# A change to a kernel

A Trainium2 kernel in Tile. Each change is traced through the code before it is run; then its result is given, and at the end why.

## The inputs

From the reference program:

~~~python
D_MODEL = 1024
BATCH = 1
SEQ = 1024
DEPTH = 2
N_EVEN = (DEPTH + 1) // 2
N_ODD = DEPTH // 2
ALPHA = (2.0 * DEPTH) ** 0.25
BETA = (8.0 * DEPTH) ** -0.25
LN_EPS = 1e-5
CONV_DIM = D_MODEL // 2
CONV_WIDTH = 31
SGU_DIM = D_MODEL // 2
SGU_GROUPS = 4
SGU_GROUP_DIM = SGU_DIM // SGU_GROUPS
CHUNK = 128
AB_IN = 2 * CONV_DIM + 2 * SGU_DIM
AB_MIX = CONV_DIM + SGU_DIM
RWKV_HEAD = 64
RWKV_HEADS = D_MODEL // RWKV_HEAD
DECAY_LORA = 64
AAA_LORA = 64
GATE_LORA = 128
GN_EPS = 64e-5
FFN_HIDDEN = -(-8 * D_MODEL // (3 * 256)) * 256
kernel_name = 'hybrid_conv_sgu_rwkv7_deepnorm'
~~~

The reference program's inputs, by name, type and shape:

~~~text
x: float32 [1, 1024, 1024]
ab_w_in: float32 [1, 1024, 2048]
ab_b_in: float32 [1, 2048]
conv_w: float32 [1, 31, 1, 512]
conv_b: float32 [1, 512]
conv_norm_g: float32 [1, 512]
conv_norm_b: float32 [1, 512]
sgu_norm_g: float32 [1, 512]
sgu_norm_b: float32 [1, 512]
sgu_w: float32 [1, 4, 128, 128]
sgu_b: float32 [1, 4, 128]
ab_w_out: float32 [1, 1024, 1024]
ab_b_out: float32 [1, 1024]
rwkv_mu: float32 [1, 6, 1024]
rwkv_w_rkv: float32 [1, 3, 1024, 1024]
rwkv_w0: float32 [1, 1024]
rwkv_w_w1: float32 [1, 1024, 64]
rwkv_w_w2: float32 [1, 64, 1024]
rwkv_a0: float32 [1, 1024]
rwkv_a_w1: float32 [1, 1024, 64]
rwkv_a_w2: float32 [1, 64, 1024]
rwkv_g_w1: float32 [1, 1024, 128]
rwkv_g_w2: float32 [1, 128, 1024]
rwkv_k_k: float32 [1, 1024]
rwkv_k_a: float32 [1, 1024]
rwkv_r_k: float32 [1, 16, 64]
rwkv_ln_g: float32 [1, 1024]
rwkv_ln_b: float32 [1, 1024]
rwkv_w_out: float32 [1, 1024, 1024]
ffn_w_in: float32 [2, 1024, 5632]
ffn_w_out: float32 [2, 2816, 1024]
ln_mix_g: float32 [2, 1024]
ln_mix_b: float32 [2, 1024]
ln_ffn_g: float32 [2, 1024]
ln_ffn_b: float32 [2, 1024]
~~~

## The kernel

This version passes the check below. Parts that the changes do not touch are left out, as marked.

~~~python
from contextlib import ExitStack
import math
import concourse.bass as bass
import concourse.tile as tile
from concourse import mybir
from concourse.masks import make_identity
F32 = mybir.dt.float32
F32R = mybir.dt.float32r
F16 = mybir.dt.float16
U8 = mybir.dt.uint8
U32 = mybir.dt.uint32
AF = mybir.ActivationFunctionType
# ... lines 13 to 15 left out
P = 128
D = 1024
T = 1024
KT = 8
TH = 512
HID = 2816
NHT = HID // P
TAPS = 31
# ... lines 24 to 26 left out
CDEC = math.exp(-0.5)
NH = 16
COLS = [("b_in", 12), ("conv_w", 4 * TAPS), ("conv_b", 4), ("cn_g", 4), ("cn_b", 4),
        ("mu", 48), ("w0", 8), ("a0", 8), ("k_k", 8), ("k_a", 8), ("r_k", 8),
        ("mix0_g", 8), ("mix0_b", 8), ("ffn0_g", 8), ("ffn0_b", 8), ("mix1_g", 8), ("mix1_b", 8)]
COFF = {}
_o = 0
for _n, _c in COLS:
    COFF[_n] = _o
    _o += _c
NCOLS = _o
ROWS = ["ab_b_out", "mix0_g", "mix0_b", "ffn0_g", "ffn0_b", "mix1_g", "mix1_b", "ffn1_g", "ffn1_b",
        "rln_g", "rln_b"]
HROWS = ["b_v", "sn_g", "sn_b", "sgu_b"]
class Ctx:
    pass
def f(ap):
    return ap.bitcast(F32)
SLOT = 1056
N_ARENA, N_W, N_RAW, N_T = 32, 8, 3, 6
# ... lines 47 to 57 stand in the diff
    c = Ctx()
    c.tc, c.nc = tc, nc
    with ExitStack() as es:
        setup(c, es, cols, rows, hrows)
        dram = es.enter_context(tc.tile_pool(name="dram", bufs=1, space=DRAM))
        xres = dram.tile([T, D], F32, name="xres")
        scr = {n: dram.tile([8, P, 8, P], F32, name=f"scr_{n}") for n in ("R", "K", "KN", "KA", "SW")}
        scrv = dram.tile([T, D], F32, name="scr_v")
        scry = dram.tile([T, D], F32, name="scr_y")
        def show(n, tiles):
            if dbg is not None and n in dbg:
                for i, a in enumerate(tiles):
                    nc.sync.dma_start(dbg[n][i * P:(i + 1) * P, :], a)
        xs, acc = phase_a(c, xT, xtok, w_ab, w_abv, w_abo, sguw)
        show("a", acc)
        x1 = ffn(c, 0, xs, acc, f_in, f_out, "ffn0", fp32_out=True, spill=xres)
        if dbg is not None and "b" in dbg:
            nc.sync.dma_start(dbg["b"], xres)
        ghid = phase_c(c, x1, scr, scrv, w_r, w_k, w_v, l_w1, l_a1, l_g1, l_w2, l_a2)
        if dbg is not None and "R" in dbg:
            for n in scr:
                nc.sync.dma_start(dbg[n], scr[n])
            nc.sync.dma_start(dbg["V"], scrv)
        phase_d(c, scr, scrv, scry, ghid, l_g2)
        if dbg is not None and "Y" in dbg:
            nc.sync.dma_start(dbg["Y"], scry)
        xs, acc = phase_e(c, scry, xres, w_o)
        show("e", acc)
        ffn(c, 1, xs, acc, f_in, f_out, "ffn1", final=out)
def setup(c, es, cols, rows, hrows):
    nc, tc = c.nc, c.tc
    const = es.enter_context(tc.tile_pool(name="const", bufs=1))
    c.pool = es.enter_context(tc.tile_pool(name="arena", bufs=1))
    c.psum = es.enter_context(tc.tile_pool(name="psum", bufs=1, space=PSUM))
    c.const = const
    colt = const.tile([P, NCOLS], F32, name="colt")
    nc.sync.dma_start(colt, cols)
    c.col = lambda n, i=0: colt[:, COFF[n] + i:COFF[n] + i + 1]
    c.colr = lambda n, i, k: colt[:, COFF[n] + i:COFF[n] + i + k]
    c.row = lambda n: rows[ROWS.index(n):ROWS.index(n) + 1, :]
    c.hrow = lambda n: hrows[HROWS.index(n):HROWS.index(n) + 1, :]
    c.ident = const.tile([P, P], F32, name="ident")
    make_identity(nc, c.ident)
    c.mhalf = const.tile([P, 64], F32, name="mhalf")
    nc.vector.memset(c.mhalf, -0.5)
def big(c, name, dtype=F32, cols=1024):
    t = c.pool.tile([P, SLOT * 4 // mybir.dt.size(dtype)], dtype, name=name, tag="big", bufs=N_ARENA)
    return t[:, 0:cols]
def tmp(c, name, dtype=F32):
    return c.pool.tile([P, 512], dtype, name=name, tag="t", bufs=N_T)
def small(c, shape, name, tag, bufs=4):
    return c.pool.tile(shape, F32, name=name, tag=tag, bufs=bufs)
def bank(c, which, name, shape=None, dtype=F32):
    return c.psum.tile(shape or [P, 512], dtype, name=name, tag="ps" + which,
                       bufs=dict(a=NB_A, b=NB_B, c=NB_C)[which])
def bcast_row(c, row_ap, n, name):
    t = c.pool.tile([P, 1024], F32, name=name, tag="row", bufs=2)
    c.nc.sync.dma_start(t[:, 0:n], row_ap[:, 0:n].to_broadcast([P, n]))
    return t
def raw_load(c, src, n=1024):
# ... lines 118 to 120 left out
def load_unit(c, src, arena=False, lo_eng=None):
    nc = c.nc
    raw = raw_load(c, src)
    if arena:
        hi, lo = big(c, "whi", F32R), big(c, "wlo", F32R)
    else:
        hi = c.pool.tile([P, 1024], F32R, name="whi", tag="w", bufs=N_W)
        lo = c.pool.tile([P, 1024], F32R, name="wlo", tag="w", bufs=N_W)
    nc.scalar.copy(hi, raw)
    (lo_eng or nc.vector).tensor_tensor(lo, raw, f(hi), op=ALU.subtract)
    return hi, lo
def split(c, hi, lo, src, on_act=True, eng=None):
    nc = c.nc
    if on_act:
        nc.scalar.copy(hi, src)
    else:
        nc.vector.tensor_copy(hi, src)
    return (eng or nc.vector).tensor_tensor(lo, src, f(hi), op=ALU.subtract)
def pace(c, ins):
    c.tc.add_manual_dep(ins.ins, c.last_mm.ins.name, mybir.DependencyInfo(
        mybir.DependencyClass.NoSync, mybir.DependencyReason.SCHED_ONLY), reason="pace")
    return ins
def act_half(c, name):
    r = []
    for q in range(4):
        hi = big(c, f"{name}h", F32R).rearrange("p (k t) -> p k t", k=2)
        lo = big(c, f"{name}l", F32R).rearrange("p (k t) -> p k t", k=2)
        r.append((hi, lo))
    return r
def mm3(c, ps, lhs, rhs, start, stop, ls, rs):
    nc = c.nc
    (ah, al), (bh, bl) = lhs, rhs
    nc.tensor.matmul(ps, ls(ah), rs(bh), start=start, stop=False)
    nc.tensor.matmul(ps, ls(ah), rs(bl), start=False, stop=False)
    c.last_mm = nc.tensor.matmul(ps, ls(al), rs(bh), start=False, stop=stop)
def proj_T(c, ps, unit, xs, m=P):
    for k in range(KT):
        mm3(c, ps, unit, xs[k // 2], k == 0, k == KT - 1, lambda w: w[:, k * m:(k + 1) * m],
            lambda a: a[:, k % 2, 0:TH])
# ... lines 160 to 163 left out
def norm(c, dst, src, n):
# ... lines 165 to 173 left out
    r = small(c, [P, 1], "rstd", "rstd")
    nc.gpsimd.tensor_tensor(r, ve, c.mhalf[:, 0:1], op=ALU.pow)
    nb = small(c, [P, 1], "nb", "nb")
    nc.vector.scalar_tensor_tensor(nb, mv[:, 0:1], -1.0, r, op0=ALU.mult, op1=ALU.mult)
    nc.scalar.activation(dst, src, AF.Identity, bias=nb, scale=r)
def ln_to_T(c, acc, tt, gname, g_row, b_row, dest, fp32_out=False):
    nc = c.nc
    norm(c, acc, acc, D)
    h, col = tt // 4, (tt % 4) * P
    for q in range(2):
        pt = bank(c, "b", "pt", [P, 4, P])
        for j in range(4):
            nc.tensor.transpose(pt[:, j, :], acc[:, (q * 4 + j) * P:(q * 4 + j + 1) * P], c.ident)
        if not fp32_out:
            tm = tmp(c, "lntmp").rearrange("p (j t) -> p j t", j=4)
        for j in range(4):
            k = q * 4 + j
            d = dest[h][k // 2][:, k % 2, col:col + P] if fp32_out else tm[:, j, :]
            if j % 2 == 0:
                nc.vector.tensor_scalar(d, pt[:, j, :], c.col(gname + "_g", k), c.col(gname + "_b", k),
                                        op0=ALU.mult, op1=ALU.add)
            else:
                nc.scalar.activation(d, pt[:, j, :], AF.Identity, bias=c.col(gname + "_b", k),
                                     scale=c.col(gname + "_g", k))
        if not fp32_out:
            for e in range(2):
                hi, lo = dest[h][q * 2 + e]
                split(c, hi[:, :, col:col + P], lo[:, :, col:col + P], tm[:, 2 * e:2 * e + 2, :])
    nc.gpsimd.tensor_tensor(acc, acc, g_row, op=ALU.mult)
    nc.gpsimd.tensor_tensor(acc, acc, b_row, op=ALU.add)
def ln_rows(c, name):
    return bcast_row(c, c.row(name + "_g"), D, "g_row"), bcast_row(c, c.row(name + "_b"), D, "b_row")
def phase_a(c, xT, xtok, w_ab, w_abv, w_abo, sguw):
    nc = c.nc
    xs = []
    def load_x(h):
        xh = act_half(c, "x")
        for q in range(4):
            raw = raw_load(c, xT[h, :, q * 1024:(q + 1) * 1024])
            rv = raw.rearrange("p (k t) -> p k t", k=2)
            split(c, xh[q][0], xh[q][1], rv)
        xs.append(xh)
    yin = [None] * 4
    consts = {}
    def load_consts():
        ca, cb, cc = big(c, "ca"), big(c, "cb"), big(c, "cc")
        for d, n in ((ca[:, 0:512], "b_v"), (ca[:, 512:], "sn_g"), (cb[:, 0:512], "sn_b"), (cb[:, 512:], "sgu_b")):
            nc.sync.dma_start(d, c.hrow(n).to_broadcast([P, 512]))
            consts[n] = d
        wsT = cc[:, 0:512].rearrange("p (g t) -> p g t", g=4)
        nc.sync.dma_start(wsT, sguw)
        nc.gpsimd.affine_select(wsT, wsT, pattern=[[0, 4], [1, P]], compare_op=ALU.is_ge, fill=0.0, base=0,
                                channel_multiplier=-1)
        consts["wsT"] = wsT
        bo = big(c, "bo_row")
# ... lines 229 to 269 stand in the diff
            nc.vector.tensor_tensor(v, p, consts["b_v"], op=ALU.add)
            nc.scalar.activation(v, v, AF.Gelu_apprx_tanh)
            norm(c, v, v, 512)
            nc.gpsimd.tensor_tensor(v, v, consts["sn_g"], op=ALU.mult)
            nc.gpsimd.tensor_tensor(v, v, consts["sn_b"], op=ALU.add)
            p = bank(c, "c", "psv", [P, 4, P])
            for g in range(4):
                nc.tensor.matmul(p[:, g, :], v[:, g * P:(g + 1) * P], consts["wsT"][:, g, :], start=True, stop=True)
# ... lines 278 to 321 stand in the diff
            for j in range(4):
                nc.tensor.transpose(p2[:, j, :], yn[:, j * P:(j + 1) * P], c.ident)
            ys = tmp(c, "ys").rearrange("p (j t) -> p j t", j=4)
            for j in range(4):
                nc.scalar.activation(ys[:, j, :], p2[:, j, :], AF.Silu, bias=c.col("cn_b", j),
# ... lines 327 to 334 stand in the diff
            tt = h * 4 + t
            a = big(c, "acc")
            acc[tt] = a
            raw = raw_load(c, xtok[tt * P:(tt + 1) * P, :])
            for n in range(2):
                p = bank(c, "a", "po")
                for q in range(4):
                    mm3(c, p, yz[h][2 + q // 2], units[q], q == 0, q == 3,
                        lambda y: y[:, q % 2, t * P:(t + 1) * P], lambda w: w[:, n * 512:(n + 1) * 512])
# ... lines 344 to 350 stand in the diff
        xn[h] = act_half(c, "xm")
        for t in range(4):
            tt = h * 4 + t
            a = acc[tt]
            for n in range(2):
                p = bank(c, "a", "po")
                for q in range(4):
                    mm3(c, p, yz[h][q // 2], units[q], q == 0, q == 3,
# ... lines 359 to 387 stand in the diff
    nc = c.nc
    g_row, b_row = ln_rows(c, lnname)
    def up(js):
        us = {}
        for j in js:
            us[j] = [load_unit(c, f_in[layer, 2 * j + e]) for e in range(2)]
            hs[j] = (big(c, "hh", F32R), big(c, "hl", F32R))
        if len(js) > 1 and js[0] == 0:
            order = [(j, h) for h in range(2) for j in js]
        else:
            order = [(j, h) for j in js for h in range(2)]
        for j, h in order:
            pp = []
            for u in us[j]:
                p = bank(c, "a", "pu")
                proj_T(c, p, u, xs[h])
                pp.append(p)
            sg = tmp(c, "sg")
            nc.scalar.activation(sg, pp[0], AF.Silu)
            nc.vector.tensor_tensor(sg, pp[1], sg, op=ALU.mult)
            split(c, hs[j][0][:, h * TH:(h + 1) * TH], hs[j][1][:, h * TH:(h + 1) * TH], sg)
    dest = []
    def down(js, hs, first, last):
        units = [load_unit(c, f_out[layer, j]) for j in js]
        for tt in range(8):
            a = acc[tt]
            for n in range(2):
                p = bank(c, "bc"[n], "pd")
                for i in range(len(js)):
                    mm3(c, p, hs[i], units[i], i == 0, i == len(js) - 1,
                        lambda y: y[:, tt * P:(tt + 1) * P], lambda w: w[:, n * 512:(n + 1) * 512])
                an = a[:, n * 512:(n + 1) * 512]
                nc.vector.scalar_tensor_tensor(an, an, ALPHA if first else 1.0, p, op0=ALU.mult, op1=ALU.add)
            if last and tt > 0:
                ln(tt - 1)
        if last:
            ln(7)
    def ln(tt):
        a = acc[tt]
        if final is not None:
            norm(c, a, a, D)
            nc.gpsimd.tensor_tensor(a, a, g_row, op=ALU.mult)
            nc.vector.tensor_tensor(a, a, b_row, op=ALU.add)
            nc.sync.dma_start(final[tt * P:(tt + 1) * P, :], a)
            return
        if tt % 4 == 0:
            dest.append([big(c, "x1").rearrange("p (k t) -> p k t", k=2) for _ in range(4)] if fp32_out
                        else act_half(c, "xf"))
        ln_to_T(c, a, tt, lnname, g_row, b_row, dest, fp32_out=fp32_out)
        if spill is not None:
            nc.sync.dma_start(spill[tt * P:(tt + 1) * P, :], a)
    hs = {}
    groups = [list(range(i, min(i + GF, NHT))) for i in range(0, NHT, GF)]
    for gi, g in enumerate(groups):
        if gi == 0:
            up(g)
        else:
            for i in g:
                up([i])
            pg = groups[gi - 1]
# ... lines 448 to 451 left out
def phase_c(c, x1, scr, scrv, w_r, w_k, w_v, l_w1, l_a1, l_g1, l_w2, l_a2):
    nc = c.nc
    sel2 = c.scan.sel2
    ghid = [big(c, f"ghid{i}", F32R) for i in range(2)]
# ... lines 456 to 458 left out
    def mix_steps(h, i, r):
        x = x1[h]
        for k in range(KT):
# ... lines 462 to 471 left out
            t_ = tmp(c, "xit")
            nc.vector.scalar_tensor_tensor(t_, xx, c.col("mu", i * 8 + k), xk, op0=ALU.mult, op1=ALU.add)
            hi, lo = r[k // 2]
# ... lines 475 to 482 left out
        for _ in range(n):
# ... lines 484 to 488 left out
    def lora1(xi, src, m, func, hi=None, lo=None):
# ... lines 490 to 492 left out
        t_ = tmp(c, "l1")
# ... lines 494 to 497 left out
        if hi is None:
            hi, lo = tmp(c, "l1h", F32R)[0:m, :], tmp(c, "l1l", F32R)[0:m, :]
# ... lines 500 to 514 left out
    def do_k(h, ha, xi):
        ua = load_unit(c, l_a2)
        for q in range(4):
# ... lines 518 to 540 left out
            for e in range(2):
                k = 2 * q + e
                pb = bank(c, "b", "pb")
# ... lines 544 to 574 left out
        lora1(xi, l_g1, P, AF.Sigmoid, hi=ghid[0][:, h * TH:(h + 1) * TH], lo=ghid[1][:, h * TH:(h + 1) * TH])
# ... lines 576 to 609 left out
def level_view(ap, m, second):
    v = ap.rearrange("p h (b e m) -> p h b e m", e=2, m=m)
    return v[:, :, :, 1 if second else 0, :]
def scan_const(c):
    nc, const = c.nc, c.const
    s = Ctx()
    PR = HG // 2
# ... lines 617 to 622 left out
    s.ident16 = const.tile([P, P], F16, name="ident16")
    nc.vector.tensor_copy(s.ident16, c.ident)
    s.rst = const.tile([P, PR, P], F32, name="rst")
# ... lines 626 to 628 left out
    mtmp = lambda n: c.pool.tile([P, 1024], F32, name="mtmp", tag="row", bufs=2)[:, 0:n]
# ... lines 630 to 635 left out
    s.mT, s.mTT = {}, {}
    m = 1
    while m < P:
        nb = P // (2 * m)
        for which in (0, 1):
            t_ = mtmp(P)
            nc.gpsimd.memset(t_, 1.0)
            v = t_.rearrange("p (b e m) -> p b e m", e=2, m=m)
# ... lines 644 to 649 left out
            d = const.tile([P, HG, 64], U8, name=f"mk{m}_{which}")
            for hh in range(HG):
                nc.vector.tensor_copy(d[:, hh, :].rearrange("p (b m) -> p b m", m=m), v[:, :, which, :])
            (s.mTT if which else s.mT)[m] = d
        m *= 2
    s.rkb = const.tile([P, 8, 2], F32, name="rkb")
    nc.vector.memset(s.rkb, 0.0)
    nc.vector.tensor_copy(s.rkb[0:64, :, 0], c.colr("r_k", 0, 8)[0:64, :])
    nc.vector.tensor_copy(s.rkb[64:128, :, 1], c.colr("r_k", 0, 8)[64:128, :])
    s.bm = const.tile([P, PR, P], F32, name="bm")
# ... lines 660 to 662 left out
    return s
class Ring:
    def __init__(self, c, name, n, count, dtype=F32):
        self.bufs, self.i = [], 0
        per = SLOT * 4 // mybir.dt.size(dtype) // n
        while len(self.bufs) < count:
            t = big(c, name, dtype, cols=per * n)
            for k in range(min(per, count - len(self.bufs))):
                self.bufs.append(t[:, k * n:(k + 1) * n])
    def __call__(self):
        r = self.bufs[self.i % len(self.bufs)]
        self.i += 1
        return r
def phase_d(c, scr, scrv, scry, ghid, l_g2):
    nc, tc, sc = c.nc, c.tc, c.scan
# ... lines 678 to 683 stand in the diff
    flat = lambda a: a.rearrange("p a b -> p (a b)")
# ... lines 685 to 723 stand in the diff
        ks = slice(g * PR, (g + 1) * PR)
        u.ld = {}
        for pair in (("SW", "KN"), ("KA", "K"), ("R",)):
            t_ = tmp(c, "ld")
            for e, nm in enumerate(pair):
                d = A2(t_[:, e * W:(e + 1) * W])
                nc.sync.dma_start(d, scr[nm][ch, :, ks, :])
                u.ld[nm] = d
        u.V = R1["V"]()
        nc.sync.dma_start(u.V, scrv[ch * P:(ch + 1) * P, g * W:(g + 1) * W])
        cl = A2(R1["cl"]())
        nc.vector.tensor_tensor_scan(flat(cl), flat(sc.rst), flat(u.ld["SW"]), 0.0, op0=ALU.mult, op1=ALU.add)
# ... lines 736 to 872 stand in the diff
            nc.vector.bn_stats(st6[:, h, :], hs(py, h))
            nc.vector.bn_aggr(mv[:, h, :], st6[:, h, :])
        ve = small(c, [P, HG], "gve", "gve", 2)
        nc.vector.tensor_scalar_add(ve, mv[:, :, 1], GN_EPS)
        rs = small(c, [P, HG], "grs", "grs", 2)
        nc.gpsimd.tensor_tensor(rs, ve, c.mhalf[:, 0:HG], op=ALU.pow)
        y = R1["y"]()
        v3 = lambda a: a.rearrange("p (h e) -> p h e", e=64)
        bc = lambda a: a.unsqueeze(2).to_broadcast([P, HG, 64])
        nc.vector.tensor_tensor(v3(y), v3(py), bc(mv[:, :, 0]), op=ALU.subtract)
        nc.gpsimd.tensor_tensor(v3(y), v3(y), bc(rs), op=ALU.mult)
        nc.gpsimd.tensor_tensor(y, y, lg[:, g * W:(g + 1) * W], op=ALU.mult)
        nc.gpsimd.tensor_tensor(y, y, lb[:, g * W:(g + 1) * W], op=ALU.add)
# ... lines 886 to 915 stand in the diff
    units = [[load_unit(c, w_o[n, q], arena=n == 1) for q in range(4)] for n in range(2)]
    acc, xn, ys = [None] * 8, [None, None], [None] * 8
    def get_y(tt):
        y = raw_load(c, scry[tt * P:(tt + 1) * P, :])
        yh = big(c, "yh", F32R).rearrange("p (k t) -> p k t", k=KT)
        yl = big(c, "yl", F32R).rearrange("p (k t) -> p k t", k=KT)
        for q in range(2):
            pt = bank(c, "b", "pt", [P, 4, P])
            for j in range(4):
                k = q * 4 + j
                nc.tensor.transpose(pt[:, j, :], y[:, k * P:(k + 1) * P], c.ident)
            split(c, yh[:, q * 4:q * 4 + 4, :], yl[:, q * 4:q * 4 + 4, :], pt)
        return yh, yl
    def mmh(tt, n):
        p = bank(c, "a", "po")
        for k in range(KT):
            mm3(c, p, ys[tt], units[n][k // 2], k == 0, k == KT - 1, lambda y_: y_[:, k, :],
                lambda w: w[:, (k % 2) * 512:(k % 2) * 512 + 512])
        an = acc[tt][:, n * 512:(n + 1) * 512]
        nc.vector.tensor_tensor(an, an, p, op=ALU.add)
    def load_acc(tt):
        acc[tt] = big(c, "acc")
        raw = raw_load(c, xres[tt * P:(tt + 1) * P, :])
        nc.gpsimd.tensor_scalar(acc[tt], raw, ALPHA, None, op0=ALU.mult)
    for h in range(2):
        ts = range(4 * h, 4 * h + 4)
        for tt in ts:
            if ys[tt] is None:
                ys[tt] = get_y(tt)
            load_acc(tt)
            mmh(tt, h)
        if h == 0:
            for tt in range(4, 8):
                ys[tt] = get_y(tt)
        xn[h] = act_half(c, "xe")
        for tt in ts:
# ... lines 952 to 956 left out
def layout(i):
    import numpy as np
    A = lambda n: np.ascontiguousarray(np.asarray(i[n]))
    x = A("x")[0]
    o = {}
    o["xT"] = np.ascontiguousarray(x.reshape(2, TH, KT, P).transpose(0, 3, 2, 1)).reshape(2, P, KT * TH)
# ... lines 963 to 967 left out
    w = A("ab_w_in")[0]
    o["w_ab"] = stat(w[:, :1536], 12)
    o["w_abv"] = mov(w[:, 1536:])
    o["w_abo"] = A("ab_w_out")[0].reshape(KT, P, D)
# ... lines 972 to 998 left out
    def l1(w):
        m = w.shape[1]
        t_ = w.reshape(KT, P, m).transpose(1, 0, 2).reshape(P, KT * m)
# ... lines 1002 to 1021 left out
~~~

## The check

Each version is built for the chip and then run in the instruction-level simulator with its race detector on. The run must end, and the outputs must be finite and agree with the reference within bounds. A version can fail by a data race, a semaphore race, a deadlock, NaN or inf, wrong values, a read of memory that it has not written, or a refusal by the build. The simulator fills memory that was never written with NaN and refuses most reads of bytes that still belong to an earlier tile. Tile gives a tile its slot at its first write; tiles of one tag take their slots in the order in which the code first writes them, while other ready work may be reordered; a deadlock over slots is found when the kernel is built. The race detector takes semaphore waits and drains, with what follows from them, as order. Queue order serves between TensorE's matmuls and transposes, except in the row-tile case below; on another engine it does not order a compute instruction's write after an earlier compute instruction's read, whatever the distance. It also counts as data races, when nothing orders them, two engines on one PSUM bank and 32-partition quadrant, reads included; two matmuls from different row tiles of one tiling mode into one bank and quadrant; and two Pool instructions in which different Q7 cores both read or both write the same 16 partitions, the cores being counted from each operand's start partition. A wait on an engine's compute instruction covers its earlier compute instructions. Most reads of SBUF or PSUM bytes last written under another tensor's name are refused, padding included.

## Change 1, to the kernel above

~~~diff
--- before.py
+++ after.py
@@ -47,11 +47,9 @@
 NB_A, NB_B, NB_C = 3, 3, 2
 GF = 2
 HG = 4
-LA = 4
-AHEAD = 1
-LO_POOL = 1000
-PUMP = (4, 2)
-CONV_DELAY = 0
+INV = 1
+ORDER = "CIPICPICICPICIPICICPICIPICPI"
+PUMP = dict(dve=4, pool=2)
 def build(tc, xT, xtok, w_ab, w_abv, w_abo, cols, rows, hrows, sguw, f_in, f_out, w_r, w_k, w_v, w_o,
           l_w1, l_a1, l_g1, l_w2, l_a2, l_g2, out, dbg=None):
     nc = tc.nc
@@ -229,41 +227,55 @@
         nc.sync.dma_start(bo, c.row("ab_b_out").to_broadcast([P, D]))
         consts["bo"] = bo
     yz, acc = [None, None], [None] * 8
-    cnt = [0]
     def unit(src):
-        cnt[0] += 1
-        return load_unit(c, src, lo_eng=nc.gpsimd if cnt[0] % 2 == 0 and cnt[0] > LO_POOL else None)
-    queue = []
-    def pump(n):
-        for i, g in enumerate(list(queue)):
-            for _ in range(n if n > 3 else PUMP[i]):
+        return load_unit(c, src)
+    queue, co = {}, []
+    def pump(n=None):
+        for k, g in list(queue.items()):
+            for _ in range(n or PUMP[k]):
                 if next(g, "end") == "end":
-                    queue.remove(g)
+                    del queue[k]
                     break
-    def in_proj(h, after_a):
+    done = {(j, h): False for j in range(4) for h in range(2)}
+    def drain(h):
+        while not all(done[j, h] for j in range(4)):
+            pump(1)
+    def in_proj():
         for j in range(4):
-            pv = bank(c, "a", "pv")
-            proj_T(c, pv, unit(w_ab[j]), xs[h])
-            pump(3)
-            pg = bank(c, "a", "pg")
-            proj_T(c, pg, unit(w_ab[4 + j]), xs[h])
-            sg = tmp(c, "sg")
-            nc.scalar.activation(sg, pg, AF.Sigmoid, bias=c.col("b_in", 4 + j))
-            if h == 0:
-                yin[j] = big(c, "yin", cols=30 + T)
-                nc.vector.memset(yin[j][:, 0:30], 0.0)
-            nc.vector.scalar_tensor_tensor(yin[j][:, 30 + h * TH:30 + (h + 1) * TH], pv, c.col("b_in", j), sg,
-                                           op0=ALU.add, op1=ALU.mult)
-            pump(3)
-        after_a()
-        u = [big(c, "u").rearrange("p (k t) -> p k t", k=2) for _ in range(2)]
+            wv, wg = unit(w_ab[j]), unit(w_ab[4 + j])
+            if j == 0:
+                load_x(1)
+                load_consts()
+            for h in range(2):
+                pv = bank(c, "a", "pv")
+                proj_T(c, pv, wv, xs[h])
+                pump()
+                pg = bank(c, "a", "pg")
+                proj_T(c, pg, wg, xs[h])
+                sg = tmp(c, "sg")
+                nc.scalar.activation(sg, pg, AF.Sigmoid, bias=c.col("b_in", 4 + j))
+                if h == 0:
+                    yin[j] = big(c, "yin", cols=30 + T)
+                    nc.vector.memset(yin[j][:, 0:30], 0.0)
+                nc.vector.scalar_tensor_tensor(yin[j][:, 30 + h * TH:30 + (h + 1) * TH], pv, c.col("b_in", j), sg,
+                                               op0=ALU.add, op1=ALU.mult)
+                pump()
+            if j == 0:
+                co.extend([[big(c, "co").rearrange("p (k t) -> p k t", k=2) for _ in range(2)] for _ in range(2)])
+                queue["pool"] = conv_pool()
+            elif j == 1:
+                queue["dve"] = conv_dve()
+        u = [[big(c, "u").rearrange("p (k t) -> p k t", k=2) for _ in range(2)] for _ in range(2)]
         for j in range(4):
-            pu = bank(c, "a", "pu")
-            proj_T(c, pu, unit(w_ab[8 + j]), xs[h])
-            nc.scalar.activation(u[j // 2][:, j % 2, :], pu, AF.Gelu_apprx_tanh, bias=c.col("b_in", 8 + j))
-            pump(3)
+            wu = unit(w_ab[8 + j])
+            for h in range(2):
+                pu = bank(c, "a", "pu")
+                proj_T(c, pu, wu, xs[h])
+                nc.scalar.activation(u[h][j // 2][:, j % 2, :], pu, AF.Gelu_apprx_tanh, bias=c.col("b_in", 8 + j))
+                pump()
         units = [unit(w_abv[q]) for q in range(4)]
-        for t in range(4):
+        for tt in range(8):
+            h, t = tt // 4, tt % 4
             p = bank(c, "a", "pvv")
             proj_tok(c, p, units, xs[h], t)
             v = tmp(c, "v")
@@ -278,44 +290,40 @@
             z = tmp(c, "z").rearrange("p (g t) -> p g t", g=4)
             nc.vector.tensor_tensor(z, p, consts["sgu_b"].rearrange("p (g t) -> p g t", g=4), op=ALU.add)
             for e in range(2):
-                ut = u[e][:, :, t * P:(t + 1) * P]
+                ut = u[h][e][:, :, t * P:(t + 1) * P]
                 nc.vector.tensor_tensor(ut, z[:, 2 * e:2 * e + 2, :], ut, op=ALU.mult)
-            pump(3)
-        yz[h] = act_half(c, "yz")
-        for e in range(2):
-            split(c, yz[h][2 + e][0], yz[h][2 + e][1], u[e])
-    def conv_dve(h, co):
-        for j in range(3):
-            o = co[j // 2][:, j % 2, :]
-            src = lambda i: yin[j][:, h * TH + i:h * TH + i + TH]
-            w = lambda i: c.col("conv_w", j * TAPS + i)
-            nc.vector.tensor_scalar(o, src(0), w(0), c.col("conv_b", j), op0=ALU.mult, op1=ALU.add)
+            pump()
+            if t == 3:
+                yz[h] = act_half(c, "yz")
+                for e in range(2):
+                    split(c, yz[h][2 + e][0], yz[h][2 + e][1], u[h][e])
+    def taps(j, h):
+        return (co[h][j // 2][:, j % 2, :], lambda i: yin[j][:, h * TH + i:h * TH + i + TH],
+                lambda i: c.col("conv_w", j * TAPS + i), c.col("conv_b", j))
+    def conv_dve():
+        for j, h in ((1, 0), (1, 1), (2, 0), (3, 0), (2, 1), (3, 1)):
+            o, src, w, b = taps(j, h)
+            pace(c, nc.vector.tensor_scalar(o, src(0), w(0), b, op0=ALU.mult, op1=ALU.add))
             for i in range(1, TAPS):
+                yield
                 pace(c, nc.vector.scalar_tensor_tensor(o, src(i), w(i), o, op0=ALU.mult, op1=ALU.add))
-                if i % 2 == 0:
-                    yield
-    def conv_pool(h, co):
-        j = 3
-        o = co[1][:, 1, :]
-        src = lambda i: yin[j][:, h * TH + i:h * TH + i + TH]
-        w = lambda i: c.col("conv_w", j * TAPS + i)
-        taps = Ring(c, "ctap", 512, 2)
-        nc.gpsimd.tensor_scalar(o, src(0), w(0), c.col("conv_b", j), op0=ALU.mult, op1=ALU.add)
-        for i in range(1, TAPS):
-            t_ = taps()
-            pace(c, nc.scalar.activation(t_, src(i), AF.Copy, scale=w(i)))
-            nc.gpsimd.tensor_tensor(o, t_, o, op=ALU.add)
-            yield
-    def conv(h):
-        co = [big(c, "co").rearrange("p (k t) -> p k t", k=2) for _ in range(2)]
-        queue.append(conv_dve(h, co))
-        queue.append(conv_pool(h, co))
-        return co
-    def conv_ln(h, co):
+            done[j, h] = True
+    def conv_pool():
+        ring = Ring(c, "ctap", 512, 2)
+        for h in range(2):
+            o, src, w, b = taps(0, h)
+            pace(c, nc.scalar.activation(o, src(0), AF.Identity, bias=b, scale=w(0)))
+            for i in range(1, TAPS):
+                yield
+                t_ = ring()
+                pace(c, nc.scalar.activation(t_, src(i), AF.Copy, scale=w(i)))
+                nc.gpsimd.tensor_tensor(o, t_, o, op=ALU.add)
+            done[0, h] = True
+    def conv_ln(h):
         for t in range(4):
             pt = bank(c, "b", "ct", [P, 4, P])
             for j in range(4):
-                nc.tensor.transpose(pt[:, j, :], co[j // 2][:, j % 2, t * P:(t + 1) * P], c.ident)
+                nc.tensor.transpose(pt[:, j, :], co[h][j // 2][:, j % 2, t * P:(t + 1) * P], c.ident)
             yn = tmp(c, "yn")
             norm(c, yn, pt.rearrange("p j t -> p (j t)"), 512)
             p2 = bank(c, "b", "ct2", [P, 4, P])
@@ -327,8 +335,7 @@
                                      scale=c.col("cn_g", j))
             for e in range(2):
                 hi, lo = yz[h][e]
-                split(c, hi[:, :, t * P:(t + 1) * P], lo[:, :, t * P:(t + 1) * P], ys[:, 2 * e:2 * e + 2, :],
-                      on_act=False)
+                split(c, hi[:, :, t * P:(t + 1) * P], lo[:, :, t * P:(t + 1) * P], ys[:, 2 * e:2 * e + 2, :])
     def out_z(h):
         units = [unit(w_abo[4 + q]) for q in range(4)]
         for t in range(4):
@@ -344,7 +351,7 @@
                 sl = slice(n * 512, (n + 1) * 512)
                 nc.vector.scalar_tensor_tensor(a[:, sl], raw[:, sl], ALPHA, p, op0=ALU.mult, op1=ALU.add)
             nc.gpsimd.tensor_tensor(a, a, consts["bo"], op=ALU.add)
-            pump(3)
+            pump()
     xn = [None, None]
     def out_y(h, rows_):
         units = [unit(w_abo[q]) for q in range(4)]
@@ -359,29 +366,21 @@
                         lambda y: y[:, q % 2, t * P:(t + 1) * P], lambda w: w[:, n * 512:(n + 1) * 512])
                 sl = slice(n * 512, (n + 1) * 512)
                 nc.vector.tensor_tensor(a[:, sl], a[:, sl], p, op=ALU.add)
-            pump(3)
+            pump()
             if t > 0:
                 ln_to_T(c, acc[tt - 1], tt - 1, "mix0", rows_[0], rows_[1], xn)
         ln_to_T(c, acc[tt], tt, "mix0", rows_[0], rows_[1], xn)
-    co = [None, None]
-    def start0():
-        load_x(1)
-        load_consts()
-        co[0] = conv(0)
-    def start1():
-        pump(100)
-        co[1] = conv(1)
     load_x(0)
     c.scan = scan_const(c)
-    in_proj(0, start0)
-    in_proj(1, start1)
-    conv_ln(0, co[0])
+    in_proj()
     out_z(0)
+    out_z(1)
+    drain(0)
+    conv_ln(0)
     rows_ = ln_rows(c, "mix0")
     out_y(0, rows_)
-    out_z(1)
-    pump(100)
-    conv_ln(1, co[1])
+    drain(1)
+    conv_ln(1)
     out_y(1, rows_)
     return xn, acc
 def ffn(c, layer, xs, acc, f_in, f_out, lnname, fp32_out=False, final=None, spill=None):
@@ -678,6 +677,7 @@
     NG = NH // HG
     PR = HG // 2
     W = PR * P
+    NA = INV + 2
     A4 = lambda a: a.rearrange("p (a t) -> p a t", a=4)
     A2 = lambda a: a.rearrange("p (a t) -> p a t", a=PR)
     AH = lambda a: a.rearrange("p (h t) -> p h t", h=HG)
@@ -685,39 +685,38 @@
     g2 = load_unit(c, l_g2)
     lg, lb = bcast_row(c, c.row("rln_g"), D, "rln_g"), bcast_row(c, c.row("rln_b"), D, "rln_b")
     R1 = {}
-    def ring(name, count, n=W, dtype=F32):
-        R1[name] = Ring(c, name, n, count, dtype)
-    ring("f1", 0)
-    for n_, k_ in (("ra", LA), ):
-        ring(n_, k_, 2 * W)
-    plan = [("ktm", LA), ("btm", LA), ("V", LA + 1), ("dm", LA + 1), ("S", 2 * NG), ("Em", 2), ("kt", 2), ("bt", 2),
-            ("rk", 2), ("cl", 2), ("U", 2), ("y", 2), ("bo", 2), ("gg", 2)]
-    pool1 = Ring(c, "f1", W, sum(k for _, k in plan))
-    bi = 0
-    for n_, k_ in plan:
-        r = Ring.__new__(Ring)
-        r.bufs, r.i = pool1.bufs[bi:bi + k_], 0
-        bi += k_
-        R1[n_] = r
-    ring("E", 4, PR * 130)
-    ring("TT", LA, HG * P, F32R)
-    zu = Ring(c, "zu", W, 5, F32R)
-    for n_, a_, b_ in (("zr", 0, 3), ("u1", 3, 5)):
-        r = Ring.__new__(Ring)
-        r.bufs, r.i = zu.bufs[a_:b_], 0
-        R1[n_] = r
-    h16 = Ring(c, "h16", HG * P, 10, F16)
-    for i_, n_ in enumerate(("lt", "L", "Tm", "Tt", "G")):
-        r = Ring.__new__(Ring)
-        r.bufs, r.i = h16.bufs[2 * i_:2 * i_ + 2], 0
-        R1[n_] = r
-    at = [big(c, "AT") for _ in range(LA * HG // 2)]
-    AT = [[A4(at[(b * HG + h) // 2][:, (h % 2) * 512:(h % 2) * 512 + 512]) for h in range(HG)] for b in range(LA)]
+    def rings(plan, n, dtype=F32):
+        pool, at = Ring(c, plan[0][0], n, sum(k for _, k in plan), dtype).bufs, 0
+        for name, k in plan:
+            r = Ring.__new__(Ring)
+            r.bufs, r.i = pool[at:at + k], 0
+            at += k
+            R1[name] = r
+    rings([("ra", INV + 3)], 2 * W)
+    rings([("ktm", NA), ("btm", NA), ("V", NG + 1), ("dm", NG + 1), ("S", 2 * NG), ("Em", 2), ("kt", 2), ("bt", 2),
+           ("rk", 2), ("cl", 2), ("U", 2), ("y", 2), ("bo", 2), ("gg", 2)], W)
+    rings([("E", 4)], PR * 130)
+    rings([("TT", 2)], HG * P, F32R)
+    rings([("zr", 3), ("u1", 2)], W, F32R)
+    rings([("lt", 2), ("L", 2), ("Tm", 2), ("Tt", 2), ("G", 2)], HG * P, F16)
+    at = [big(c, "AT") for _ in range(NA * HG // 2)]
+    AT = [[A4(at[(b * HG + h) // 2][:, (h % 2) * 512:(h % 2) * 512 + 512]) for h in range(HG)] for b in range(NA)]
     for i, t_ in enumerate(at):
         (nc.vector if i % 2 else nc.gpsimd).memset(t_, 0.0)
     for b in R1["G"].bufs:
         nc.gpsimd.memset(b, 0.0)
     S = [None] * NG
+    last, fresh = [None], [True]
+    def keep(ins):
+        if fresh[0] and last[0] is not None:
+            tc.add_manual_dep(ins.ins, last[0].ins.name, mybir.DependencyInfo(
+                mybir.DependencyClass.NoSync, mybir.DependencyReason.SCHED_ONLY), reason="order")
+        fresh[0] = False
+        last[0] = ins
+    def mm(*a, **k):
+        keep(nc.tensor.matmul(*a, **k))
+    def tr(*a):
+        keep(nc.tensor.transpose(*a))
     def prep(n, ch, g):
         u = Ctx()
         u.n, u.ch, u.g = n, ch, g
@@ -736,137 +735,150 @@
         u.clx = A2(R1["E"]())
         nc.vector.tensor_tensor(u.clx[:, :, 1:129], cl, cl[:, :, 63:64].to_broadcast([P, PR, P]), op=ALU.subtract)
         nc.vector.tensor_scalar_mul(u.clx[:, :, 0:1], cl[:, :, 63:64], -1.0)
-        u.dmid = small(c, [P, PR, 1], "dmid", "dmid", LA + 1)
+        u.dmid = small(c, [P, PR, 1], "dmid", "dmid", NG + 1)
         nc.scalar.activation(u.dmid, u.clx[:, :, 0:1], AF.Exp, scale=CDEC)
-        u.dend = small(c, [P, PR, 1], "dend", "dend", LA + 2)
+        u.dend = small(c, [P, PR, 1], "dend", "dend", NG + 2)
         nc.scalar.activation(u.dend, u.clx[:, :, 128:129], AF.Exp, scale=-CDEC)
         if ch > 0:
             u.dm = A2(R1["dm"]())
             dv = small(c, [P, PR, 1], "dv", "dv", 2)
             nc.vector.tensor_tensor(dv, us[n - NG].dend, u.dmid, op=ALU.mult)
             nc.gpsimd.tensor_tensor(u.dm, sc.bm, dv.to_broadcast([P, PR, P]), op=ALU.mult)
-        return u
-    def prep2(u):
-        ch, g, ld = u.ch, u.g, u.ld
+        us[n] = u
+    def decay(u):
+        ld = u.ld
         E = A2(R1["E"]())
         nc.scalar.activation(E[:, :, 0:129], u.clx[:, :, 0:129], AF.Exp, scale=-CDEC)
         Em = A2(R1["Em"]())
         nc.scalar.activation(Em, u.clx[:, :, 1:129], AF.Exp, scale=CDEC)
         u.ra = A2(R1["ra"]())
+        u.kt, u.bt, u.rk = A2(R1["kt"]()), A2(R1["bt"]()), A2(R1["rk"]())
+        nc.vector.tensor_tensor(u.bt, ld["KA"], Em, op=ALU.mult)
+        nc.vector.tensor_tensor(u.kt, ld["K"], Em, op=ALU.mult)
         nc.vector.tensor_tensor(u.ra[:, :, 0:P], ld["R"], E[:, :, 1:129], op=ALU.mult)
         nc.vector.tensor_tensor(u.ra[:, :, P:], ld["KN"], E[:, :, 0:128], op=ALU.mult)
-        kt = A2(R1["kt"]())
-        nc.vector.tensor_tensor(kt, ld["K"], Em, op=ALU.mult)
-        bt = A2(R1["bt"]())
-        nc.vector.tensor_tensor(bt, ld["KA"], Em, op=ALU.mult)
-        rk = A2(R1["rk"]())
-        nc.gpsimd.tensor_tensor(rk, ld["R"], ld["K"], op=ALU.mult)
-        pb = bank(c, "c", "pb")
-        for k in range(PR):
-            nc.tensor.matmul(pb[:, 2 * k:2 * k + 2], rk[:, k, :], sc.rkb[:, g * PR + k, :], start=True, stop=True)
-        u.bon = small(c, [P, HG], "bon", "bon", LA)
-        nc.vector.tensor_copy(u.bon, pb[:, 0:HG])
-        for nm, src in (("ktm", kt), ("btm", bt)):
-            p = bank(c, "c", "ptm", [P, PR, P])
-            for k in range(PR):
-                nc.tensor.transpose(p[:, k, :], src[:, k, :], c.ident)
-            d = A2(R1[nm]())
-            nc.scalar.copy(d, p)
-            setattr(u, nm, d)
-        Tm, Tt = AH(R1["Tm"]()), AH(R1["Tt"]())
-        idb = sc.ident16.unsqueeze(1).to_broadcast([P, HG, P])
-        nc.vector.tensor_copy(Tm, idb)
-        nc.vector.tensor_copy(Tt, idb)
-        u.AT = AT[u.n % LA]
-        lt = AH(R1["lt"]())
+        nc.gpsimd.tensor_tensor(u.rk, ld["R"], ld["K"], op=ALU.mult)
+    def scores(u):
+        u.AT = AT[u.n % NA]
+        u.lt = AH(R1["lt"]())
         for h in range(HG):
             rows = slice((h % 2) * 64, (h % 2) * 64 + 64)
             k = h // 2
             p = bank(c, "c", "pA", [P, 4, P])
-            nc.tensor.matmul(flat(p[:, 0:2, :]), bt[rows, k, :], u.ra[rows, k, :], start=True, stop=True)
-            nc.tensor.matmul(flat(p[:, 2:4, :]), kt[rows, k, :], u.ra[rows, k, :], start=True, stop=True)
+            mm(flat(p[:, 0:2, :]), u.bt[rows, k, :], u.ra[rows, k, :], start=True, stop=True)
+            mm(flat(p[:, 2:4, :]), u.kt[rows, k, :], u.ra[rows, k, :], start=True, stop=True)
             nc.vector.copy_predicated(u.AT[h], sc.mA, p)
-            nc.scalar.copy(lt[:, h, :], u.AT[h][:, 1, :])
-        L = AH(R1["L"]())
+            nc.scalar.copy(u.lt[:, h, :], u.AT[h][:, 1, :])
+            yield
+        pb = bank(c, "c", "pb")
+        for k in range(PR):
+            mm(pb[:, 2 * k:2 * k + 2], u.rk[:, k, :], sc.rkb[:, u.g * PR + k, :], start=True, stop=True)
+        u.bon = small(c, [P, HG], "bon", "bon", NA)
+        nc.vector.tensor_copy(u.bon, pb[:, 0:HG])
+        yield
+        for nm, src in (("ktm", u.kt), ("btm", u.bt)):
+            p = bank(c, "c", "ptm", [P, PR, P])
+            for k in range(PR):
+                tr(p[:, k, :], src[:, k, :], c.ident)
+            d = A2(R1[nm]())
+            nc.scalar.copy(d, p)
+            setattr(u, nm, d)
+        u.Tm, u.Tt = AH(R1["Tm"]()), AH(R1["Tt"]())
+        idb = sc.ident16.unsqueeze(1).to_broadcast([P, HG, P])
+        nc.vector.tensor_copy(u.Tm, idb)
+        nc.vector.tensor_copy(u.Tt, idb)
+        yield
+        u.L = AH(R1["L"]())
         p16 = bank(c, "b", "pL", [P, HG, P], F16)
         for h in range(HG):
-            nc.tensor.transpose(p16[:, h, :], lt[:, h, :], sc.ident16)
-        nc.scalar.copy(L, p16)
-        nc.vector.copy_predicated(level_view(Tt, 1, True), sc.mTT[1].unsqueeze(3), level_view(lt, 1, True))
-        nc.vector.copy_predicated(level_view(Tm, 1, False), sc.mT[1].unsqueeze(3), level_view(L, 1, False))
+            tr(p16[:, h, :], u.lt[:, h, :], sc.ident16)
+        nc.scalar.copy(u.L, p16)
+        nc.vector.copy_predicated(level_view(u.Tt, 1, True), sc.mTT[1].unsqueeze(3), level_view(u.lt, 1, True))
+        nc.vector.copy_predicated(level_view(u.Tm, 1, False), sc.mT[1].unsqueeze(3), level_view(u.L, 1, False))
+        yield
+    def inverse(u):
+        L, Tm, Tt = u.L, u.Tm, u.Tt
         G = AH(R1["G"]())
-        u.TT = AH(R1["TT"]())
         m = 2
         while m < P:
             v4 = lambda a: a.rearrange("p h (b m) -> p h b m", m=m)
             pX = bank(c, "b", "pX", [P, 2, HG, 64])
             pg, pt, pq = pX[:, 0], pX[:, 1], pX[:, 0]
             for h in range(HG):
-                nc.tensor.matmul(pg[:, h, :], L[:, h, :], level_view(Tt, m, True)[:, h], start=True, stop=True)
+                mm(pg[:, h, :], L[:, h, :], level_view(Tt, m, True)[:, h], start=True, stop=True)
             nc.scalar.copy(level_view(G, m, True), v4(pg))
+            yield
             for h in range(HG):
-                nc.tensor.matmul(pt[:, h, :], Tm[:, h, :], level_view(G, m, True)[:, h], start=True, stop=True)
+                mm(pt[:, h, :], Tm[:, h, :], level_view(G, m, True)[:, h], start=True, stop=True)
             nc.vector.copy_predicated(level_view(Tt, m, True), v4(sc.mTT[m]), v4(pt))
             if m < 64:
                 for h in range(HG):
-                    nc.tensor.matmul(pq[:, h, :], G[:, h, :], level_view(Tm, m, False)[:, h], start=True, stop=True)
+                    mm(pq[:, h, :], G[:, h, :], level_view(Tm, m, False)[:, h], start=True, stop=True)
                 nc.vector.copy_predicated(level_view(Tm, m, False), v4(sc.mT[m]), v4(pq))
+            else:
+                u.TT = AH(R1["TT"]())
+                nc.scalar.copy(u.TT, Tt)
+            yield
             m *= 2
-        nc.scalar.copy(u.TT, Tt)
     def chain(u, nxt):
         g, ch = u.g, u.ch
-        A = u.AT
+        A, S0 = u.AT, S[g]
         hs = lambda t_, h: t_[:, h * 64:(h + 1) * 64]
         pz = bank(c, "a", "pz")[:, 0:W]
-        first = [True]
-        def mm(p, l, r):
-            nc.tensor.matmul(p, l, r, start=first[0], stop=False, skip_group_check=True)
-            first[0] = False
-        if S[g] is not None:
+        begun = set()
+        def add(name, p, l, r):
+            mm(p, l, r, start=name not in begun, stop=False, skip_group_check=True)
+            begun.add(name)
+        if S0 is not None:
             for k in range(PR):
-                mm(pz[:, k * P:(k + 1) * P], u.ra[:, k, P:], S[g][:, k, :])
+                add("z", pz[:, k * P:(k + 1) * P], u.ra[:, k, P:], S0[:, k, :])
         for h in range(HG):
-            mm(hs(pz, h), A[h][:, 3, :], hs(u.V, h))
+            add("z", hs(pz, h), A[h][:, 3, :], hs(u.V, h))
         z = R1["zr"]()
         nc.scalar.copy(z, pz)
+        yield
         p1 = bank(c, "a", "p1")[:, 0:W]
         for h in range(HG):
-            nc.tensor.matmul(hs(p1, h), u.TT[:, h, :], hs(z, h), start=True, stop=True)
+            mm(hs(p1, h), u.TT[:, h, :], hs(z, h), start=True, stop=True)
         u1 = R1["u1"]()
         nc.scalar.copy(u1, p1)
+        yield
         for h in range(HG):
-            mm(hs(pz, h), A[h][:, 1, :], hs(f(u1), h))
+            add("z", hs(pz, h), A[h][:, 1, :], hs(f(u1), h))
         r1 = R1["zr"]()
         nc.vector.tensor_tensor(r1, pz, f(u1), op=ALU.subtract)
+        yield
+        if nxt is not None:
+            pS = A2(bank(c, "a", "pS")[:, 0:W])
+            for k in range(PR):
+                add("S", pS[:, k, :], u.ktm[:, k, :], u.V[:, k * P:(k + 1) * P])
+        yield
         p2 = bank(c, "a", "p2")[:, 0:W]
         for h in range(HG):
-            nc.tensor.matmul(hs(p2, h), u.TT[:, h, :], hs(r1, h), start=True, stop=True)
+            mm(hs(p2, h), u.TT[:, h, :], hs(r1, h), start=True, stop=True)
         U = R1["U"]()
         nc.vector.tensor_tensor(U, p2, f(u1), op=ALU.add)
+        yield
+        py = bank(c, "a", "py")[:, 0:W]
+        if S0 is not None:
+            for k in range(PR):
+                add("y", py[:, k * P:(k + 1) * P], u.ra[:, k, 0:P], S0[:, k, :])
+        for h in range(HG):
+            add("y", hs(py, h), A[h][:, 2, :], hs(u.V, h))
+        yield
         if nxt is not None:
-            dm = nxt.dm
-            pS = A2(bank(c, "a", "pS")[:, 0:W])
             for k in range(PR):
-                nc.tensor.matmul(pS[:, k, :], u.ktm[:, k, :], u.V[:, k * P:(k + 1) * P], start=(k == 0),
-                                 stop=False, skip_group_check=True)
-                nc.tensor.matmul(pS[:, k, :], u.btm[:, k, :], U[:, k * P:(k + 1) * P], start=False,
-                                 stop=False, skip_group_check=True)
+                add("S", pS[:, k, :], u.btm[:, k, :], U[:, k * P:(k + 1) * P])
             Sn = A2(R1["S"]())
-            if S[g] is not None:
-                nc.vector.tensor_tensor(Sn, pS, S[g], op=ALU.add)
-                nc.vector.tensor_tensor(Sn, Sn, dm, op=ALU.mult)
+            if S0 is not None:
+                nc.vector.tensor_tensor(Sn, pS, S0, op=ALU.add)
+                nc.vector.tensor_tensor(Sn, Sn, nxt.dm, op=ALU.mult)
             else:
-                nc.vector.tensor_tensor(Sn, pS, dm, op=ALU.mult)
-        py = bank(c, "a", "py")[:, 0:W]
-        first[0] = True
-        if S[g] is not None:
-            for k in range(PR):
-                mm(py[:, k * P:(k + 1) * P], u.ra[:, k, 0:P], S[g][:, k, :])
+                nc.vector.tensor_tensor(Sn, pS, nxt.dm, op=ALU.mult)
+            S[g] = Sn
+        yield
         for h in range(HG):
-            mm(hs(py, h), A[h][:, 2, :], hs(u.V, h))
-            mm(hs(py, h), A[h][:, 0, :], hs(U, h))
-        if nxt is not None:
-            S[g] = Sn
+            add("y", hs(py, h), A[h][:, 0, :], hs(U, h))
         st6 = small(c, [P, HG, 6], "st6", "st6", 2)
         mv = small(c, [P, HG, 2], "mv", "mv", 2)
         for h in range(HG):
@@ -886,30 +898,38 @@
         bo = R1["bo"]()
         nc.gpsimd.tensor_tensor(v3(bo), v3(u.V), bc(u.bon), op=ALU.mult)
         nc.gpsimd.tensor_tensor(y, y, bo, op=ALU.add)
+        yield
         pg = bank(c, "c", "pg")[:, 0:W]
-        mm3(c, pg, ghid, g2, True, True, lambda a: a[:, ch * P:(ch + 1) * P], lambda w: w[:, g * W:(g + 1) * W])
+        gw = slice(g * W, (g + 1) * W)
+        for i, (a, w) in enumerate(((0, 0), (0, 1), (1, 0))):
+            mm(pg, ghid[a][:, ch * P:(ch + 1) * P], g2[w][:, gw], start=i == 0, stop=i == 2)
         gg = R1["gg"]()
         nc.scalar.copy(gg, pg)
         nc.gpsimd.tensor_tensor(y, y, gg, op=ALU.mult)
-        nc.sync.dma_start(scry[ch * P:(ch + 1) * P, g * W:(g + 1) * W], y)
+        nc.sync.dma_start(scry[ch * P:(ch + 1) * P, gw], y)
+        yield
     seq = [(ch, g) for ch in range(8) for g in range(NG)]
-    us = {}
-    np_, n2 = 0, 0
-    def need_prep(k):
-        nonlocal np_
-        while np_ <= k and np_ < len(seq):
-            us[np_] = prep(np_, *seq[np_])
-            np_ += 1
-    for i in range(len(seq)):
-        while n2 < min(i + LA - AHEAD, len(seq)):
-            need_prep(n2)
-            prep2(us[n2])
-            n2 += 1
-        nxt = None
-        if i + NG < len(seq):
-            need_prep(i + NG)
-            nxt = us[i + NG]
-        chain(us[i], nxt)
+    us, n0, n1 = {}, 0, 0
+    for i in range(-INV - 1, len(seq)):
+        while n0 < min(i + NG + 1, len(seq)):
+            prep(n0, *seq[n0])
+            n0 += 1
+        while n1 < min(i + INV + 3, len(seq)):
+            decay(us[n1])
+            n1 += 1
+        gens = {}
+        if i >= 0:
+            gens["C"] = chain(us[i], us.get(i + NG))
+        if 0 <= i + INV < len(seq):
+            gens["I"] = inverse(us[i + INV])
+        if i + INV + 1 < len(seq):
+            gens["P"] = scores(us[i + INV + 1])
+        for s in ORDER:
+            if s in gens:
+                fresh[0] = True
+                next(gens[s], None)
+        for gen in gens.values():
+            assert next(gen, "end") == "end"
 def phase_e(c, scry, xres, w_o):
     nc = c.nc
     g_row, b_row = ln_rows(c, "mix1")
~~~

### Trace

1. Hunks in order.
   - Constants: LA, AHEAD, LO_POOL and CONV_DELAY go; INV=1, ORDER and a dict PUMP come.
   - in_proj covers both halves, with conv generators (`conv_dve`, `conv_pool`) and 4 `u` tiles (tag "big").
   - v loop runs over 8 tt, with yz split at t==3.
   - conv_ln, out_z and out_y: pump counts and a new tail order.
   - phase_d rings: `rings(...)`, NA=3, `("E", 4)`, V/dm NG+1, TT 2, plus the `keep` edges.
   - prep/prep2 become prep, decay, scores, inverse and a staged chain.
   - The driver loop starts at i=-2.

2. Arena in phase_a, 32 slots. xs takes 16, consts 4, yin 4, ctap 1, co 4, u 4: 33 tiles in all. Does the last one lack a slot? A slot is taken at first write.
   - `conv_dve` enters at j=2, 4 steps a pump; 8 pumps give 32 before the u loop and 64 after it.
   - Tap 0 of (2,0) falls in step 61, so co[0][1] is first written after u(3,1). Total then: 16+4+4+1+3+4 = 32.
   - co[1][1] waits for step 121. By then xs[0], last read at tt=3, has given back 8 slots.
   - yz[0][2..3] takes 4 of those. The sum fits at the worst point.

3. Phase_a tail. By the end of out_z(1) `conv_dve` has had 24+8 = 32 pumps, 128 steps, and (3,0) ends in step 121, so `drain(0)` has nothing left. `conv_pool` ends at step 61 of 72. `drain(1)` runs to step 181. conv_ln(h) then reads complete co[h]. acc 8, co 4, remaining yin 2 and yz leave room for xn. out_z writes acc before out_y adds to it. Closed.

4. Phase_d space: ghid 2, ra 2, f1 42 buffers at 4 a tile = 11, E 1, TT 1, zr/u1 2, F16 3, AT 6: 28 of 32.

5. Stage counts. ORDER has 9 C, 12 I, 7 P. chain yields 9 times, inverse 2 for each of 6 levels = 12, scores 4+1+1+1 = 7. The final `assert next(gen, "end") == "end"` holds.

6. Tag "t" has 6 slots and prep takes 3 `ld` tiles. At i=-2, `n0 < min(i + NG + 1, ...)` = 3 gives prep 0, 1, 2: 9 tiles before any decay. Is that a slot deadlock? Prep 2's `ld` loads need decay(0) to release unit 0's tiles. decay(0) touches E buffer 3, Em, ra, kt, bt, rk and no new "t" tile, and depends on none of prep 2's `ld` loads. It is ready work that may go ahead, so no cycle shows. Later only two units are held at once, 6 tiles.

7. PSUM in chain. Tag a holds 3: pz, p1, pS, then p2 and py as pz and p1 are released; pS lives until Sn. `add` sets start once per name: pS k=0 clears the bank's bits, and k=1 finds them clear and overwrites, as the Trainium skill's PSUM page states. pz is read by ACT between matmuls, then accumulated again; Tile tracks that dependency.

8. Ring lifetimes, steady state at i: prep i+4, decay i+3, scores i+2, inverse i+1, chain i. ra has 4 buffers: i+3 against i, distinct. kt/bt/rk 2: decay i+3 replaces i+1, already scored. AT 3: i, i+1, i+2. V 5: i+4 against i. TT 2: i+1 against i. dend 6 holds i..i+4. These close.

9. The E ring has 4 buffers and two users: prep's `u.clx = A2(R1["E"]())` and decay's `E = A2(R1["E"]())`. Can decay receive a live clx? Calls by hand:
   - i=-2: prep0→0, prep1→1, prep2→2; `n1 < i + INV + 3` = 2: decay0→3, decay1→0 (clx0 already consumed by decay0).
   - i=-1: prep3→1 (clx1 consumed by decay1); n1<3: decay2 is call 6, 6 mod 4 = 2.
   - Buffer 2 still holds clx of unit 2, the unit being decayed.
   - i=0: prep4→3, decay3→0 with clx3 in 1. i=1: prep5→1, decay4→2 with clx4 in 3. From k=3, prep is call 2k-1 and decay 2k+2, a gap of 3, so no further clash.

10. Consequence for unit 2 (ch 0, g 2). `nc.scalar.activation(E[:, :, 0:129], u.clx[:, :, 0:129], AF.Exp, scale=-CDEC)` writes in place. Next, `nc.scalar.activation(Em, u.clx[:, :, 1:129], AF.Exp, scale=CDEC)` reads E in place of clx. Both name the same arena tile, so Tile orders them; it is neither a race nor a refused read. Em becomes exp(CDEC·exp(-CDEC·clx)).

11. Finite or not? cl is a running sum of SW, and clx subtracts column 63, so with positive SW early tokens have negative clx and E above 1. CDEC is about 0.607. fp32 exp overflows past 88.7, so E above about 146, clx below -8.2: a mean SW of 0.13 over 63 tokens. If SW is near 0.5, clx is -31, E about 1e8, and Em is inf.
    - Smaller SW can still break: `nc.scalar.copy(u.lt[:, h, :], ...)` stores scores in F16, which overflows above 65504. E about 18 gives Em about 6e4, at a mean SW near 0.08.
    - An inf in lt enters L, Tt and the inverse's matmuls, where inf times 0 gives NaN.
    - w0's values are not printed, so very small decays would leave finite wrong numbers.

12. Wrong bt and kt feed AT, ktm, btm and the state S of group 2, hence later chunks and the output.

13. Weighing: the E-ring clash is certain on every schedule, at decay(2). The "t" slots (step 6) are a lesser doubt. Double exponentiation most likely overflows fp32 or F16, so inf or NaN is forecast, with finite wrong values the alternative.

Verdict before the run: it produces NaN or inf (chance of passing: 4 in 100).

### Result

The version produced NaN or inf.

~~~text
NonfiniteError: dt.float32@E_10662_set+521:[[1056, 128], [130, 2], [1, 128]]_acted has 2679 nonfinite elements, 8.1756591796875%
~~~

## Trying a fix

Steps 9 and 10 found it: offset 521 of the E tile is 2*260+1, buffer 2's columns 1:129, `decay`'s second read of `u.clx` for unit 2, already exponentiated. A repair can keep waiting clx buffers apart from scratch E; separate rings ensure this within one tile.

~~~diff
--- before.py
+++ after.py
@@ -696,5 +696,5 @@
     rings([("ktm", NA), ("btm", NA), ("V", NG + 1), ("dm", NG + 1), ("S", 2 * NG), ("Em", 2), ("kt", 2), ("bt", 2),
            ("rk", 2), ("cl", 2), ("U", 2), ("y", 2), ("bo", 2), ("gg", 2)], W)
-    rings([("E", 4)], PR * 130)
+    rings([("clx", 3), ("E", 1)], PR * 130)
     rings([("TT", 2)], HG * P, F32R)
     rings([("zr", 3), ("u1", 2)], W, F32R)
@@ -733,5 +733,5 @@
         cl = A2(R1["cl"]())
         nc.vector.tensor_tensor_scan(flat(cl), flat(sc.rst), flat(u.ld["SW"]), 0.0, op0=ALU.mult, op1=ALU.add)
-        u.clx = A2(R1["E"]())
+        u.clx = A2(R1["clx"]())
         nc.vector.tensor_tensor(u.clx[:, :, 1:129], cl, cl[:, :, 63:64].to_broadcast([P, PR, P]), op=ALU.subtract)
         nc.vector.tensor_scalar_mul(u.clx[:, :, 0:1], cl[:, :, 63:64], -1.0)
~~~

At i=-2 three clx buffers hold units 0, 1, 2; prep 3 takes unit 0's after decay(0), and later only two wait at once. E lives inside one decay, so one buffer suffices, with Tile ordering its reuse. Space stays at one arena tile. The other ring lifetimes hold on recount. The remaining risk is a race or wrong value further on that the non-finite stop hid. Chance of passing: 88 in 100.

The patched version passed the check.

The run confirms that separate clx and E rings close the fault, and that no later race or wrong value was hidden behind it; the patched version was not run on a chip. The patch cures the fault and keeps the arena total. It gives up overlap on E: a later `decay` waits for the readers of the one buffer. Five buffers in the shared `("E", 4)` ring would also leave no clash, by count, for one more arena tile.

## Why change 1 failed

The rule is the ring's own: `self.bufs[self.i % len(self.bufs)]` gives a buffer out again after four calls, whether or not its reader has run. A `decay` therefore gets its own clx when it comes exactly four calls after its `prep`.

In the kernel before the change, `need_prep(n2)` followed by `prep2` kept that distance at 1 for units 0 to 2, 2 for units 3 and 31, and 3 for the rest. A chip would compute the same wrong arithmetic (not run): both accesses are ordered, and only the order is wrong.

The trace in hindsight. The forecast was right, by the real cause. Step 9 decided it, and the message bears it out; the pass of the patched version agrees. The counts in steps 3 to 5 and the thresholds of step 11 hold on recount. One detail is false: step 9 gives decay as call 2k+2 and a gap of 3 for every unit from 3 on, but the last unit, 31, has no prep after its own, so its decay is call 63, a gap of 2. No clash follows from that. The result settles step 6: the build found no slot deadlock in tag "t". It also settles the doubt of step 11, that w0 is not printed: Em itself became nonfinite in fp32, so the F16 route was not needed. That the values were large enough rested on a guess about SW.

To carry over. When a change reorders the calls that draw from a shared round-robin ring, number every call and check that no call lands on a buffer whose value code further on, in the same step or in another, has still to read, in the prologue as well as the steady state.
